# A change to a kernel

A Trainium2 kernel in raw Bass. Each change is traced through the code before it is run; then its result is given, and at the end why.

## The inputs

From the reference program:

~~~python
D_MODEL = 1024
BATCH = 1
SEQ = 256
DEPTH = 2
N_MIXERS = 4
Q_BLOCK = 128
GATHER_CHUNK = 16
MAX_POS_OFFSET = 4096
MLA_HEADS = 8
MLA_NOPE = 128
MLA_ROPE = 64
MLA_V = 128
MLA_Q_RANK = 256
MLA_KV_RANK = 256
ROPE_BASE = 10000.0
MOBA_HEADS = 8
MOBA_HD = 128
MOBA_BLOCK = 256
MOBA_TOPK = 3
NSA_HEADS = 8
NSA_GROUPS = 2
NSA_HD = 128
NSA_CMP_LEN = 32
NSA_CMP_STRIDE = 16
NSA_SEL_BLOCK = 64
NSA_SEL_TOPN = 16
NSA_WINDOW = 512
NSA_FORCE_BONUS = 100.0
SB_HEADS = 8
SB_HD = 128
D_FF = 2816
CONV_W = 3
LN_EPS = 1e-5
RMS_EPS = 1e-6
NEG = -1e30
TINY = 1e-30
DEEPNORM_ALPHA = (2 * DEPTH) ** 0.25
DEEPNORM_BETA = (8 * DEPTH) ** -0.25
HEAD_DIM = 64
A_Q_HEADS = 8
A_KV_HEADS = 2
A_GROUP = A_Q_HEADS // A_KV_HEADS
WINDOW = 128
BLOCK = 128
B_HEADS = 8
A_WIDTH = A_Q_HEADS * HEAD_DIM
A_KV_WIDTH = A_KV_HEADS * HEAD_DIM
B_WIDTH = B_HEADS * HEAD_DIM
ATTN_WIDTH = A_WIDTH + B_WIDTH
ATTN_IN = sum(ATTN_SPLITS)
REL_BUCKETS = 32
REL_MAX_EXACT = 16
REL_MAX_DIST = 128
LRU_BLOCKS = 8
def setup_inputs(seed=0):
    out = dict(first_inputs(seed))
    for name, value in second_inputs(seed + 1).items():
        if name != "x":
            out[name + "_2"] = value
    return out
def setup_inputs(seed=0):
    import zlib
    import numpy as np
    out = dict(_drawn_inputs(seed))
    spreads = {}
    factors = {'ffn_conv_b': 8.0,
     'mla_q_norm': 8.0,
     'mla_kv_norm': 8.0,
     'rel_bias_2': 8.0,
     'norm_g_2': 7.186,
     'ada_b_2': 3.603,
     'attn_sinks_2': 64.0,
     'attn_b_f_2': 4.105,
     'lru_conv_b_2': 6.17,
     'lru_w_a_2': 3.219,
     'lru_b_a_2': 64.0,
     'lru_b_x_2': 33.728}
    for name, (base, spread) in spreads.items():
        noise = np.random.default_rng([zlib.crc32(name.encode()), seed]).standard_normal(out[name].shape)
        drawn = base * np.exp(spread * noise) if base else spread * noise
        out[name] = __import__('jax').numpy.asarray(drawn.astype(out[name].dtype))
    for name, factor in factors.items():
        out[name] = (out[name] * factor).astype(out[name].dtype)
    return out
~~~

## The kernel

This version passes the check below. Parts that the changes do not touch are left out, as marked.

~~~python
from contextlib import ExitStack
import numpy as np
import concourse.bass as bass
from concourse import mybir
P = 128
D = 1024
KT = D // P
S = 256
QB = S // P
DFF = 2816
FT = DFF // P
FI = FT // 2
# ... lines 13 to 34 left out
RAW = 3
UNITS = 6
UL = 1024
AHEAD = UNITS - 1
MODRAW = 2
# ... lines 40 to 106 left out
    for m, pair in enumerate(((q[0], kv[0]), (kr[0], q[1]), (kr[1], kv[1]))):
# ... lines 108 to 169 left out
def build(nc, w, consts, out):
# ... lines 171 to 183 left out
    def unit0(*key):
        return 2 * chunk_of[key]
    landed, count = [], [0] * RAW
# ... lines 187 to 191 left out
    mod_landed, count = [], [0] * MODRAW
    for n, (_, _, parts) in enumerate(mods):
        if n in early:
            mod_landed.append(16)
        else:
            count[mod_slot[n]] += 16 * len(parts)
            mod_landed.append(count[mod_slot[n]])
    with ExitStack() as ctx:
# ... lines 200 to 202 left out
        def sem(name):
            if name not in sems:
                sems[name] = ctx.enter_context(nc.semaphore(name))
            return sems[name]
# ... lines 207 to 212 left out
        o_hi = sb("o_hi", [P, KT * S], F32R)
        o_lo = sb("o_lo", [P, KT * S], F32R)
# ... lines 215 to 217 left out
        qz = sb("qz", [P, KT * S])
        kk = sb("kk", [P, 12 * S])
        vv = sb("vv", [P, 2 * 12 * P])
        of = sb("of", [P, KT * S])
# ... lines 222 to 237 left out
        ebias = nc.dram_tensor("ebias", [8, SKEW, CAUSAL], F32, kind="Internal").ap()
        bank = [ctx.enter_context(nc.psum_tensor(f"bank{i}", [P, 512], F32)) for i in range(8)]
        def tiles(t, a, b):
            return t[:, a * S:b * S]
# ... lines 242 to 258 left out
        ident = const(C_ID, P)
# ... lines 260 to 264 left out
        modacc = [of[:, :] if g in (3, 5, 7) else kk[:, 8 * S:12 * S] if g == 2 else modsum[:, :] for g in range(NG)]
# ... lines 266 to 272 left out
        def qrows(t, h):
            return qz[:, t * D + 512 * h:t * D + 512 * h + 512]
        gain_row = [bias[:, 4 * S:8 * S], bias[:, 4 * S:8 * S], vv[:, 0:D], of[:, 0:D]]
        offset_row = [vv[:, 0:D], kk[:, 8 * S:12 * S], vv[:, D:2 * D], of[:, D:2 * D]]
# ... lines 277 to 281 left out
        last_unit = [unit0("mla_o", 3) + 1, unit0("ffo", 0, FI - 1) + 1, unit0("moba_o", 3) + 1,
                     unit0("ffo", 1, FI - 1) + 1, unit0("attn_o", 3) + 1, unit0("lru_o", 3) + 1]
# ... lines 284 to 316 left out
        def raw_unit(u):
            at = (u % 2) * unit_len[u - 1]
            return raw[:, u // 2 % RAW, at:at + unit_len[u]]
        HEAD = {"mla": 0, "moba": 8, "swa": 16, "fgt": 24}
        SCALE = {"mla": (NOPE + ROPE) ** -0.5, "moba": 128 ** -0.5, "swa": HD2 ** -0.5, "fgt": HD2 ** -0.5}
        turn_keys = [("moba_in", i) for i in range(12)] + [("f", 0), ("a_kv", 0)]
        turn_keys += [(n, m) for n in ("a_q", "b_q", "b_k", "b_v") for m in range(2)]
        turn_keys += [(n, m) for n in ("a_gate", "xr", "l_gate") for m in range(4)]
        turn_banks = [0, 1, 2, 3, 0, 1, 2, 3, 7, 4, 5, 6] + [0, 1, 2, 3, 4, 5, 6, 7, 4, 5] + [6, 7, 4, 5]
        turn_banks += [0, 1, 2, 3, 0, 1, 2, 3]
        turn_of = {key: n for n, key in enumerate(turn_keys)}
# ... lines 328 to 336 stand in the diff
        }
        gate_raw = [None, tiles(qz, 0, 2), tiles(qz, 2, 4), tiles(kk, 0, 2)]
        row_units = {"mla_o": 5, "moba_o": 4, "attn_o": 2, "lru_o": 0}
        gate_banks = [[(5, 6), (7, 3)], [(1, 5), (6, 7)]]
# ... lines 341 to 343 left out
        def first_slot(k):
            return modraw[:, k // 2, k % 2 * D:k % 2 * D + D] if k < 4 else (vv, of)[k // 2 - 2][:, k % 2 * D:k % 2 * D + D]
# ... lines 346 to 351 left out
        def _(sp):
            def weights(n, halves=range(2)):
                key, parts, width = chunks[n]
                if key[0] in paired:
                    for i in halves:
                        src = parts[i][0]
                        dst = raw_unit(2 * n + i).rearrange("p (k c) -> p k c", c=src.shape[2])
# ... lines 359 to 391 left out
            def free_chunk(n):
                if 2 * (n - RAW) < split0:
                    sp.wait_ge(sem("w_used"), 2 * (n - RAW) + 2)
                else:
                    sp.wait_ge(sem("w_lo_ready"), 2 * (n - RAW) + 2 - split0)
# ... lines 397 to 414 left out
        def _(pool):
# ... lines 416 to 438 left out
            def alibi_table(h):
                if h >= 2:
                    pool.wait_ge(sem("shifted"), 8 + h - 1)
                pool.tensor_scalar(alibi[h % 2], dist, -(2.0 ** -(h + 1)) / SCALE["moba"], None,
# ... lines 443 to 470 left out
        def _(pe):
            fold_n = [0]
            def start_unit(u):
                pe.wait_ge(sem("w_hi_ready"), u + 1 - split0)
                pe.wait_ge(sem("w_lo_ready"), u + 1 - split0)
            def start_whole(u):
                pe.wait_ge(sem(f"w_in{u // 2 % RAW}_{u % 2}"), landed[u // 2])
            def feature_product(dst, u, cut, a_hi, a_lo, first, last):
                pe.matmul(dst, cut(hi(u)), a_hi, start=first, stop=False, skip_group_check=True)
                pe.matmul(dst, cut(hi(u)), a_lo, start=False, stop=False, skip_group_check=True)
                return pe.matmul(dst, cut(lo(u)), a_hi, start=False, stop=last, skip_group_check=True)
            def token_product(dst, u, cut, a_hi, a_lo, first, last):
                pe.matmul(dst, a_hi, cut(hi(u)), start=first, stop=False, skip_group_check=True)
                pe.matmul(dst, a_hi, cut(lo(u)), start=False, stop=False, skip_group_check=True)
                return pe.matmul(dst, a_lo, cut(hi(u)), start=False, stop=last, skip_group_check=True)
# ... lines 486 to 490 left out
            def rising_product(dst, u, k, kt, width, step, e):
                a_hi, a_lo = tiles(h_hi, kt, kt + 1), tiles(h_lo, kt, kt + 1)
                parts = range(width // step)
                for f in parts:
                    at = k * width + f * step
                    out = dst[0:step, f * S:(f + 1) * S]
                    pe.matmul(out, hi(u)[:, at:at + step], a_hi, start=kt == 0 and f == 0, stop=False,
                              skip_group_check=True)
                    pe.matmul(out, lo(u)[:, at:at + step], a_hi, start=False, stop=False, skip_group_check=True)
                pe.wait_ge(sem("h_ready"), 8 * e - 8 + kt + 1)
                for f in parts:
                    at = k * width + f * step
                    out = dst[0:step, f * S:(f + 1) * S]
                    ins = pe.matmul(out, hi(u)[:, at:at + step], a_lo, start=False, stop=kt == KT - 1,
                                    skip_group_check=True)
                return ins
            def columns_unit(key, i, dst, a, width=256, e=None):
# ... lines 508 to 510 left out
                for k in range(4):
                    kt = 4 * i + k
                    if e is not None:
                        wait_high(e - 1, kt)
                        ins = rising_product(dst, u, k, kt, width, step, e)
                        continue
                    for f in range(width // step):
                        at = k * width + f * step
                        ins = feature_product(dst[0:step, f * S:(f + 1) * S], u, lambda r: r[:, at:at + step],
                                              tiles(a[0], kt, kt + 1), tiles(a[1], kt, kt + 1), kt == 0 and f == 0,
                                              kt == KT - 1)
# ... lines 522 to 525 left out
            def token_unit(key, i, dst):
                u = unit0(*key) + i
                start_unit(u)
                for k in range(4):
                    kt = 4 * i + k
                    for t in range(2):
                        at = kt * S + t * P
                        ins = token_product(dst[:, t * S:(t + 1) * S], u, lambda r: r[:, k * 256:(k + 1) * 256],
                                            h_hi[:, at:at + P], h_lo[:, at:at + P], kt == 0 and t == 0, kt == KT - 1)
# ... lines 535 to 548 left out
            def fold(g, b, parts=range(4)):
                pe.wait_ge(sem("mod_summed"), mod_end[g])
                for part in parts[:mod_width[g] // (4 * P)]:
# ... lines 552 to 555 left out
                        ins = pe.matmul(bank[b[n % len(b)]][:, :], ones[:, :], modacc[g][:, part * 512:part * 512 + 512],
                                        start=True, stop=True)
                    else:
                        for i in range(4):
                            at = (4 * part + i) * P
                            ins = pe.transpose(bank[b[n % len(b)]][:, i * P:(i + 1) * P], modacc[g][:, at:at + P], ident)
                    ins.then_inc(sem("fold_turned"), 1)
                    fold_n[0] += 1
            def keep_busy(count):
                for _ in range(count):
                    pe.matmul(bank[0][:, 0:S], o_hi[:, 0:P], tiles(o_hi, 0, 1), start=True, stop=True,
                              skip_group_check=True)
            def norm_turns(n):
                src = x if norm_src[n] == "x" else qz
                i, p = turn_index[n], norm_projection[n]
                pe.wait_ge(sem("fold_summed"), fold_n[0])
                keep_busy(5)
                pe.wait_ge(sem("acc_read"), 4 * p + 3)
                keep_busy(5)
                pe.wait_ge(sem("acc_read"), 4 * p + 4)
                keep_busy(5)
                if n == 4:
                    pe.wait_ge(sem("x_full"), 1)
                    keep_busy(8)
                    pe.wait_ge(sem("x_full"), 3)
                    keep_busy(8)
                    pe.wait_ge(sem("x_full"), 4)
                    keep_busy(8)
                    for half in range(2):
                        for t in range(2):
# ... lines 586 to 589 left out
                            for m in range(4 * half, 4 * half + 4):
                                ins = pe.transpose(h_slot(m)[:, t * P:(t + 1) * P],
                                                   src[:, t * D + m * P:t * D + (m + 1) * P], ident)
                                if t and m % 2:
                                    ins.then_inc(sem("xn_turned"), 1)
                    return
                for t in range(2):
                    if t:
                        pe.wait_ge(stage("offset_ready", n), 2 * order(n) + 2)
                        keep_busy(5)
                        pe.wait_ge(stage("rooted", n), 2 * order(n) + 2)
                        keep_busy(5)
                    for m in range(KT):
                        if m % 4 == 0:
                            if t:
                                pe.wait_ge(sem("xn_dve"), 2 * i + 1 + m // 4)
                            else:
                                pe.wait_ge(sem("xn_act"), 2 * i + 1 + m // 4)
                        if t == 0 and m % 2 == 0:
                            pe.wait_ge(sem("acc_read"), 4 * norm_projection[n] + m // 2 + 1)
                        ins = pe.transpose(h_slot(m)[:, t * P:(t + 1) * P], src[:, t * D + m * P:t * D + (m + 1) * P],
                                           ident)
                        if t and m % 2:
                            ins.then_inc(sem("xn_turned"), 1)
            def score(kind, scores, h):
                g = HEAD[kind] + h
# ... lines 616 to 619 left out
                for i, (q, k) in enumerate(ops):
                    pe.matmul(b[:, 0:P], q[:, 0:P], k[:, 0:P], start=i == 0, stop=i == len(ops) - 1,
                              skip_group_check=True)
                for i, (q, k) in enumerate(ops):
                    ins = pe.matmul(b[:, P:CAUSAL], q[:, P:S], k[:, 0:S], start=False, stop=i == len(ops) - 1,
                                    skip_group_check=True)
                ins.then_inc(sem("scores"), 1)
            def attention(kind, scores, value, pair, beside):
                h0 = HEAD[kind]
                for t in range(HEADS + 2):
                    if t + 1 < HEADS:
                        score(kind, scores, t + 1)
                    if 1 <= t <= HEADS:
                        g = h0 + t - 1
# ... lines 634 to 636 left out
                        for i in range(3):
                            ins = pe.transpose(bank[2][:, i * P:(i + 1) * P],
                                               prob[:, (g % SD) * CAUSAL + i * P:(g % SD) * CAUSAL + (i + 1) * P],
                                               ident)
                        ins.then_inc(sem("prob_turned"), 1)
                    if t >= 2:
                        h = t - 2
                        g = h0 + h
# ... lines 645 to 652 stand in the diff
                                  skip_group_check=True)
                        ins = pe.matmul(dst[:, P:S], value(h, 1), pt[:, S:CAUSAL], start=False, stop=True,
                                        skip_group_check=True)
# ... lines 656 to 688 stand in the diff
            def ffn(l):
                for i in range(FI + 1):
                    n = l * FI + i
                    if i < FI:
# ... lines 693 to 705 left out
                    if i:
                        u0 = unit0("ffo", l, i - 1)
                        pe.wait_ge(sem("ff_g_ready"), n)
                        slot = lambda u: 2 * ((n - 1) % 2) + u - u0
                        if i < FI:
                            for u in (u0, u0 + 1):
                                start_unit(u)
                                deferred = i == FI - 1 and u > u0
                                for t, h in BLOCKS[:3] if deferred else BLOCKS:
                                    ins = row_block(u, (o_hi, o_lo), slot(u), t, h, i == 1 and u == u0, False)
                                if not deferred:
                                    ins.then_inc(sem("w_used"), 1)
                        else:
                            for u in (u0, u0 + 1):
                                start_unit(u)
                            for t, h in BLOCKS[:3]:
                                for u in (u0, u0 + 1):
                                    ins = row_block(u, (o_hi, o_lo), slot(u), t, h, False, u > u0)
                                ins.then_inc(sem("acc_done"), 1)
                            held = 2 * ((n - 2) % 2) + 1
                            row_block(unit0("ffo", l, FI - 2) + 1, (o_hi, o_lo), held, 1, 1, False, False).then_inc(sem("w_used"), 1)
                            row_block(u0, (o_hi, o_lo), slot(u0), 1, 1, False, False).then_inc(sem("w_used"), 1)
                            row_block(u0 + 1, (o_hi, o_lo), slot(u0 + 1), 1, 1, False, True).then_inc(sem("w_used"), 1)
# ... lines 729 to 732 left out
            for m in range(KT):
                for t in range(2):
                    at = (m % 2) * S + t * P
                    ins = pe.transpose(bank[4 + m // 2][:, at:at + P], x[:, t * D + m * P:t * D + (m + 1) * P],
                                       ident)
# ... lines 738 to 745 left out
            def idle_turns(count):
                for i in range(count):
                    pe.transpose(bank[7][:, i % 4 * P:(i % 4 + 1) * P], ident, ident)
# ... lines 749 to 752 left out
            for j in range(2):
                for i in range(4):
                    at = (8 * j + i) * P
                    ins = pe.transpose(bank[2 + j][:, i * P:(i + 1) * P], modsum[:, at:at + P], ident)
                ins.then_inc(sem("first_turned"), 1)
            def mla_unit(u, dst, i, width=256):
                step = min(width, P)
                start_whole(u)
                for k in range(4):
                    kt = 4 * i + k
                    pe.wait_ge(sem("h_full"), kt + 1)
                    for f in range(width // step):
                        at = k * width + f * step
                        ins = pe.matmul(dst[0:step, f * S:(f + 1) * S], raw_unit(u)[:, at:at + step],
                                        tiles(hf, kt, kt + 1), start=kt == 0 and f == 0, stop=kt == KT - 1,
                                        skip_group_check=True)
# ... lines 769 to 810 left out
            def uq(j):
                u0 = unit0("uq", j)
                if j:
                    pe.wait_ge(sem("uq_copied"), 3)
                for u in (u0, u0 + 1):
                    start_whole(u)
                    kt = u - u0
                    for i in range(6):
                        ins = pe.matmul(bank[5 + i // 2][:, (i % 2) * S:(i % 2 + 1) * S],
                                        raw_unit(u)[:, i * P:(i + 1) * P], ranks[kt], start=kt == 0 and i % 2 == 0,
# ... lines 821 to 833 left out
            def ukv_unit(j, kt):
# ... lines 835 to 843 left out
                for h in range(4):
                    pe.matmul(key_bank[j][h // 2][:, (h % 2) * S:(h % 2 + 1) * S],
                              raw_unit(u)[:, h * 256:h * 256 + P], a, start=kt == 0 and h % 2 == 0, stop=kt == 1,
                              skip_group_check=True)
# ... lines 848 to 929 left out
            pe.transpose(bank[7][:, P:2 * P], mask[:, 0:P], ident).then_inc(sem("f_turned"), 1)
# ... lines 931 to 941 left out
            pe.matmul(bank[7][0:16, S + P:2 * S], f_log[:, 0:16], ones[:, :], start=True, stop=False,
                      skip_group_check=True)
            pe.matmul(bank[7][0:16, S + P:2 * S], f_log[:, 16:32], not_later, start=False, stop=True,
                      skip_group_check=True).then_inc(sem("f_summed"), 1)
# ... lines 946 to 1012 left out
        def _(act):
            nxt = [split0]
            def ahead(u):
                while nxt[0] <= min(u, NU - 1):
                    v = nxt[0]
                    act.wait_ge(sem(f"w_in{v // 2 % RAW}_{v % 2}"), landed[v // 2])
                    if v >= split0 + UNITS:
                        act.wait_ge(sem("w_used"), v - UNITS + 1)
                    act.activation(hi(v), raw_unit(v), ACT.Copy).then_inc(sem("w_hi_ready"), 1)
                    nxt[0] += 1
            def product(*key):
                u = unit0(*key) + 1
                ahead(u + AHEAD)
# ... lines 1026 to 1053 left out
            def normed(n, t, h):
# ... lines 1055 to 1057 left out
                else:
                    ins = act.activation(qrows(t, h), xrows(t, h), ACT.Copy, scale=nst(t, N_R))
                ins.then_inc(sem("xn_act"), 1)
            def evict(n):
                e, i = norm_h[n], turn_index[n]
                def high(m):
                    act.wait_ge(sem("h_evicted"), 8 * i + m + 1)
                    act.activation(tiles(h_hi, m, m + 1), tiles(hf, m, m + 1), ACT.Copy).then_inc(
# ... lines 1066 to 1118 left out
            def attention(kind, pair, first, beside=lambda t: None):
                h0 = HEAD[kind]
                sc = SCALE[kind]
                units = beside_units[kind]
                for t in range(-1, HEADS + 2):
                    first(t)
                    if 1 <= t <= HEADS:
                        g = h0 + t - 1
# ... lines 1127 to 1131 left out
                        act.activation(head_cols(probT, g % 2), bank[2][:, 0:CAUSAL], ACT.Copy).then_inc(
                            sem("probT_ready"), 1)
                    if t + 1 < HEADS:
                        g = h0 + t + 1
# ... lines 1136 to 1142 left out
                        if kind == "swa":
                            act.activation(st[:, 8:10], st[:, 2:4], ACT.Exp,
                                           bias=sinks[:, t + 1:t + 2]).then_inc(sem("sink_ready"), 1)
                    beside(t)
                    if t >= 2:
# ... lines 1148 to 1155 stand in the diff
                            act.activation(tiles(of, n, n + 1), bank[3][:, 0:S], ACT.Copy).then_inc(
                                sem("pair_read"), 1)
                    if t + 1 < HEADS:
                        g = h0 + t + 1
# ... lines 1160 to 1162 left out
                        act.activation(p[:, 0:P], p[:, 0:P], ACT.Copy, scale=st[:, 6:7]).then_inc(
                            sem("prob_part"), 1)
                        act.activation(p[:, P:CAUSAL], p[:, P:CAUSAL], ACT.Copy, scale=st[:, 7:8]).then_inc(
                            sem("prob_ready"), 1)
                    if t in units:
                        ahead(units[t] + AHEAD)
            def ffn(l):
                w2, cb = pcol[f"conv_w{l}"], pcol[f"conv_b{l}"]
                for i in range(FI):
# ... lines 1172 to 1190 left out
                    act.activation(tiles(o_hi, s, s + 2), tiles(gated, s, s + 2), ACT.Copy).then_inc(
# ... lines 1192 to 1203 left out
            for b, rows in ((1, PB[1]), (2, PB[2]), (0, PB[0]), (3, PB[3]), (4, PB[4])):
# ... lines 1205 to 1208 left out
                for name, n in rows:
                    s = srcs[name]
                    if name in ("c", "c_2"):
                        at += n
                        continue
# ... lines 1214 to 1219 left out
            for m in range(4):
                act.wait_ge(sem("x_turned"), 2 * m + 2)
                act.activation(tiles(qz, 2 * m, 2 * m + 2), bank[4 + m][:, :], ACT.Copy).then_inc(sem("x_copied"), 1)
            act.wait_ge(sem("params_turned"), 1)
            for b, rows in enumerate(PB):
                n = sum(r[1] for r in rows)
                act.activation(cols[:, b * P:b * P + n], bank[b // 4][:, (b % 4) * P:(b % 4) * P + n],
                               ACT.Copy).then_inc(sem("cols_ready"), 1)
            def first_rows(i):
                act.wait_ge(sem("first_coefs"), i + 1)
                for m in range(4 * i, 4 * i + 4):
                    act.activation(tiles(hf, m, m + 1), tiles(qz, m, m + 1), ACT.Identity, bias=lncol[:, 8 + m:9 + m],
# ... lines 1232 to 1236 left out
            act.activation(probT[0:8, 0:2 * S], bank[3][0:8, :], ACT.Copy, scale=1 / SCALE["swa"]).then_inc(
# ... lines 1238 to 1248 left out
            act.activation(tiles(kk, 4, 5)[0:64, :], bank[2][0:64, 0:S], ACT.Copy).then_inc(sem("kr_copied"), 1)
# ... lines 1250 to 1255 left out
            def ukv_out(j):
                for i, b in enumerate(((0, 1), (4, 5))[j]):
                    act.activation(tiles(kk, 4 * j + 2 * i, 4 * j + 2 * i + 2), bank[b][:, :], ACT.Copy).then_inc(
                        sem("ukv_copied"), 1)
                for t, b in enumerate(((2, 4), (6, 7))[j]):
                    at = (t * 12 + 4 * j) * P
                    act.activation(vv[:, at:at + 4 * P], bank[b][:, :], ACT.Copy).then_inc(sem("ukv_copied"), 1)
            for j in range(2):
                act.wait_ge(sem("w_used"), unit0("uq", j) + 2)
                act.activation(tiles(qz, 4 * j, 4 * j + 2), bank[5][:, :], ACT.Copy).then_inc(sem("uq_copied"), 1)
                act.activation(tiles(qz, 4 * j + 2, 4 * j + 4), bank[6][:, :], ACT.Copy).then_inc(sem("uq_copied"), 1)
                if j:
                    act.wait_ge(sem("q_rotated"), 1)
                act.activation(tiles(of, 4, 6), bank[7][:, :], ACT.Copy).then_inc(sem("uq_copied"), 1)
# ... lines 1270 to 1276 left out
            attention("mla", False, mla_first)
# ... lines 1278 to 1288 left out
            def moba_out(i):
# ... lines 1290 to 1297 left out
                act.activation(dst, src, ACT.Copy).then_inc(sem("turn_read"), 1)
# ... lines 1299 to 1324 left out
            act.activation(tiles(kk, 8, 10), b[:, :], ACT.Copy).then_inc(sem("turn_read"), 1)
            for m in range(2):
                b = turned(("a_q", m))
                act.activation(tiles(qz, 2 * m, 2 * m + 2), b[:, :], ACT.Copy).then_inc(sem("turn_read"), 1)
            def b_out(name, m):
                b = bank_of[(name, m)]
                if name == "b_q":
                    act.activation(tiles(qz, 4 + 2 * m, 6 + 2 * m), b[:, :], ACT.Copy).then_inc(sem("turn_read"), 1)
                if name == "b_k":
                    dst = grid(kk[:, (4 + 4 * m) * S:(8 + 4 * m) * S], 2)
                    act.activation(dst[:, :, 0:S], grid(b[:, :], 2), ACT.Copy, scale=half[0]).then_inc(
                        sem("bk_low"), 1)
                    act.activation(dst[:, :, S:2 * S], grid(b[:, :], 2), ACT.Copy, scale=half[1]).then_inc(
# ... lines 1338 to 1360 left out
            def mixed_high(m):
                act.wait_ge(sem("head_gated"), m + 1)
                act.activation(tiles(o_hi, 2 * m, 2 * m + 2), tiles(of, 2 * m, 2 * m + 2), ACT.Copy).then_inc(
                    sem("o_hi_ready"), 1)
# ... lines 1365 to 1367 left out
            def fgt_first(t):
                if t in (2, 4, 6):
                    m = t // 2
                    act.wait_ge(sem("w_used"), unit0("a_gate", 1) + t)
                    act.activation(gate_raw[m], bank_of[("a_gate", m)][:, :], ACT.Copy).then_inc(
# ... lines 1373 to 1398 left out
            def branch_high(m):
                act.wait_ge(sem("xc_full"), 2 * m + 2)
                act.activation(tiles(o_hi, 2 * m, 2 * m + 2), tiles(kk, 2 * m, 2 * m + 2), ACT.Copy).then_inc(
                    sem("xc_hi"), 1)
            def decay(i):
                a, b = 4 * i, 4 * i + 4
                act.wait_ge(sem("rate_ready"), 4 * i + 4)
                act.activation(tiles(bias, a, b), tiles(qz, a, b), ACT.Tanh).then_inc(sem("rate_tanh"), 1)
                act.wait_ge(sem("rate_tanh"), i + 1)
                act.activation(tiles(of, a, b), tiles(qz, a, b), ACT.Exp, scale=2.0).then_inc(sem("decay_exp"), 1)
                act.wait_ge(sem("decay_exp"), 2 * i + 1)
                act.activation(tiles(qz, a, b), tiles(qz, a, b), ACT.Exp).then_inc(sem("decay_exp"), 1)
# ... lines 1411 to 1427 left out
            def gated_high(m):
                act.wait_ge(sem("l_gated"), m + 1)
                act.activation(tiles(o_hi, 2 * m, 2 * m + 2), tiles(kk, 2 * m, 2 * m + 2), ACT.Copy).then_inc(
                    sem("o_hi_ready"), 1)
# ... lines 1432 to 1459 left out
            def out_rows(t, count):
                act.wait_ge(sem("gained"), count)
                act.wait_ge(stage("recip_ready", 6), 2 * order(6) + t + 1)
                act.activation(qrows(t, 1), gained_rows(t, 1), ACT.Copy, scale=nst(t, N_R)).then_inc(sem("out_act"), 1)
# ... lines 1464 to 1475 left out
        def _(dve):
# ... lines 1477 to 1483 left out
            def ahead(u):
                while nxt[0] <= min(u, NU - 1):
                    v = nxt[0]
                    dve.wait_ge(sem("w_hi_ready"), v + 1 - split0)
                    dve.tensor_tensor(lo(v), raw_unit(v), hi(v).bitcast(F32), ALU.subtract).then_inc(
# ... lines 1489 to 1554 left out
            def out_projection(name, after=lambda i: None):
                u0 = unit0(name, 0)
# ... lines 1557 to 1690 left out
            def attention(kind, pair, bias_of, beside=lambda t: None, after=lambda t: None):
                h0 = HEAD[kind]
                units = beside_units[kind]
                for t in range(-1, HEADS + 2):
                    h = t + 1
                    g = h0 + h
                    st = stat[:, (g % SD) * 12:(g % SD + 1) * 12]
                    if h < HEADS:
# ... lines 1699 to 1702 left out
                        if kind == "moba":
# ... lines 1704 to 1711 left out
                        if kind == "swa":
                            link(dve.tensor_scalar(st[:, 10:12], st[:, 0:2], SCALE[kind], sinks[:, h:h + 1],
# ... lines 1714 to 1716 left out
                        else:
                            dve.tensor_scalar(st[:, 2:4], st[:, 0:2], -SCALE[kind], None, ALU.mult).then_inc(
                                sem("shifted"), 1)
                    beside(t)
                    if t in units:
                        ahead(units[t] + AHEAD - 1)
                    if h < HEADS:
                        dve.wait_ge(sem("exped"), 2 * g + 2)
                        if kind == "swa":
# ... lines 1726 to 1734 stand in the diff
            def entry(l):
                if l == 0:
                    coefficients(2, mod8(4, 0), mod8(4, 1), pcol["ln_g"][:, 8:16], pcol["ln_b"][:, 8:16])
                else:
                    coefficients(4, mod8(7, 0), mod8(7, 1), pcol["norm_g"][:, 0:8])
            def ffn(l):
                w01 = pcol[f"conv_w{l}"]
                for i in range(FI):
# ... lines 1743 to 1762 left out
                    dve.tensor_tensor(tiles(o_lo, s, s + 2), tiles(gated, s, s + 2),
                                      tiles(o_hi, s, s + 2).bitcast(F32), ALU.subtract).then_inc(
# ... lines 1765 to 1855 left out
            link(dve.tensor_scalar(tiles(of, 6, 7), tiles(kk, 7, 8), half[0], None, ALU.mult))
            dve.tensor_scalar(tiles(of, 7, 8), tiles(kk, 7, 8), half[1], None, ALU.mult).then_inc(
                sem("kr_ready"), 1)
            def rotate(j):
                dve.wait_ge(sem("q_swapped"), j + 1)
                link(dve.tensor_tensor(grid(tiles(kk, 8, 10), 2), grid(tiles(of, 4, 6), 2), row_times(cos, 2),
# ... lines 1862 to 1864 left out
                dve.tensor_tensor(tiles(of, 2 * j, 2 * j + 2), tiles(kk, 8, 10), tiles(kk, 10, 12),
# ... lines 1866 to 1885 left out
            attention("mla", False, causal, mla_beside, mla_after)
# ... lines 1887 to 1890 left out
            out_projection("mla_o", after_mla)
# ... lines 1892 to 1904 left out
            attention("moba", False, lambda t: (alibi[t % 2][:, 0:P], alibi[t % 2][:, P:CAUSAL]), after=moba_after)
# ... lines 1906 to 1909 left out
            out_projection("moba_o", after_moba)
# ... lines 1911 to 1960 left out
            def mixed(m):
# ... lines 1962 to 1967 left out
                dve.tensor_tensor(tiles(of, 2 * m, 2 * m + 2), tiles(of, 2 * m, 2 * m + 2), gate,
                                  ALU.mult).then_inc(sem("head_gated"), 1)
            def o_low(src, m, count):
                dve.wait_ge(sem("o_hi_ready"), count + m + 1)
                dve.tensor_tensor(tiles(o_lo, 2 * m, 2 * m + 2), tiles(src, 2 * m, 2 * m + 2),
# ... lines 1973 to 1979 stand in the diff
                if t == 6:
                    fold(9, (6, 7))
                    coefficients(5, mod8(9, 0), mod8(9, 1), pcol["norm_g"][:, 8:16])
                if t in (7, 9):
                    modulate(1)
# ... lines 1985 to 1996 stand in the diff
            link(dve.scalar_tensor_tensor(small[:, 80:88], small[:, 56:64], 2.0, small[:, 80:88], ALU.mult, ALU.add))
            link(dve.tensor_scalar(lam8, small[:, 80:88], -LRU_C, None, ALU.mult))
            def after_attention(i):
                if i >= 2:
                    modulate(1)
            out_projection("attn_o", after_attention)
# ... lines 2003 to 2006 left out
            def xc_low(m):
                dve.wait_ge(sem("xc_hi"), m + 1)
                dve.tensor_tensor(tiles(o_lo, 2 * m, 2 * m + 2), tiles(kk, 2 * m, 2 * m + 2),
                                  tiles(o_hi, 2 * m, 2 * m + 2).bitcast(F32), ALU.subtract).then_inc(
                                      sem("xc_ready"), 1)
            def branch(m):
                u = unit0("xr", m) + 1
                ahead(u + AHEAD - 2)
# ... lines 2015 to 2030 left out
            def rates(i):
                for k in range(4):
                    n = 4 * i + k
                    dve.wait_ge(sem("rg_read"), 8 * i + k + 1)
                    dve.tensor_scalar(tiles(qz, n, n + 1), tiles(qz, n, n + 1), lam8[:, n:n + 1], None,
                                      ALU.mult).then_inc(sem("rate_ready"), 1)
            def ratio(i):
                a, b = 4 * i, 4 * i + 4
                dve.wait_ge(sem("decay_exp"), 2 * i + 2)
                dve.scalar_tensor_tensor(tiles(of, a, b), tiles(of, a, b), 1.0, tiles(bias, a, b), ALU.add,
                                         ALU.mult).then_inc(sem("ratio_ready"), 1)
            def scans(i):
# ... lines 2043 to 2045 left out
                link(dve.tensor_tensor(tiles(vv, a, b), tiles(vv, a, b), tiles(of, a, b), ALU.mult))
                for n in range(a, b):
                    dve.tensor_tensor_scan(tiles(bias, n, n + 1), tiles(qz, n, n + 1), tiles(vv, n, n + 1), 0.0,
# ... lines 2049 to 2055 left out
            ahead(unit0("xr", 0) + 1 + AHEAD)
# ... lines 2057 to 2059 left out
            ahead(unit0("xr", 1) + 1 + AHEAD)
            modulate(1)
            xc_low(1)
            ahead(unit0("l_gate", 0) + AHEAD)
# ... lines 2064 to 2067 left out
            ahead(unit0("xr", 2) + 1 + AHEAD)
            branch(3)
            xc_low(3)
            ahead(unit0("xr", 3) + 1 + AHEAD)
            modulate(1)
            scans(0)
            modulate(1)
            ahead(unit0("l_gate", 1) + AHEAD)
            rates(1)
            ahead(unit0("wax", 1) + 1 + AHEAD)
            ratio(1)
# ... lines 2079 to 2093 stand in the diff
                                  ALU.mult).then_inc(sem("gained"), 1)
            dve.wait_ge(sem("final_in"), 16)
            block_sum(5, 0, False)
            dve.wait_ge(sem("z_ready"), 21)
            gained(0, 0)
# ... lines 2099 to 2118 left out
def kernel(**inputs):
# ... lines 2120 to 2123 left out
    for name in INPUTS:
        a = np.ascontiguousarray(inputs[name])
        arrays[f"in_{name}"] = a
        w[name] = nc.dram_tensor(f"in_{name}", a.shape, mybir.dt.from_np(a.dtype), kind="ExternalInput").ap()
    table = constants()
    arrays["in_constants"] = table
    consts = nc.dram_tensor("in_constants", table.shape, F32, kind="ExternalInput").ap()
    out = nc.dram_tensor("out_x", (1, S, D), F32, kind="ExternalOutput").ap()
# ... lines 2132 to 2134 left out
~~~

## The check

Each version is built for the chip and then run in the instruction-level simulator with its race detector on. The run must end, and the outputs must be finite and agree with the reference within bounds. A version can fail by a data race, a semaphore race, a deadlock, NaN or inf, wrong values, a read of memory that it has not written, or a refusal by the build. The simulator fills memory that was never written with NaN and refuses most reads of bytes that still belong to an earlier tile.

## Change 1, to the kernel above

~~~diff
--- before.py
+++ after.py
@@ -328,9 +328,9 @@
         bank_of = {key: bank[b] for key, b in zip(turn_keys, turn_banks)}
         turn_before = {key: max([i + 1 for i in range(n) if turn_banks[i] == turn_banks[n]], default=0)
                        for n, key in enumerate(turn_keys)}
-        split0 = unit0("mla_o", 0)
+        split0 = unit0("mla_o", 3) + 2
         beside_units = {
-            "mla": {t: split0 + t + 1 - AHEAD for t in range(-1, 9)},
+            "mla": {},
             "moba": {t: unit0("moba_in", 9) + t for t in range(6)} | {t: unit0("moba_o", 0) + t - 6 for t in range(6, 10)},
             "swa": {t: unit0("b_q", 0) + t for t in range(10)},
             "fgt": {t: unit0("a_gate", 1) + t for t in range(6)} | {t: unit0("attn_o", 0) + t - 7 for t in (7, 8)},
@@ -645,8 +645,10 @@
                         pe.wait_ge(sem("probT_ready"), g + 1)
                         if pair and h >= 2 and h % 2 == 0:
                             pe.wait_ge(sem("pair_read"), outs0[kind] + h // 2)
-                        if not pair and h:
-                            pe.wait_ge(sem("o_ready"), g)
+                        if kind == "mla" and h:
+                            pe.wait_ge(sem("o_full"), h)
+                        if kind == "moba" and h:
+                            pe.wait_ge(sem("o_ready"), h)
                         dst = bank[3][:, 0:S]
                         pt = head_cols(probT, g % 2)
                         pe.matmul(dst, value(h, 0), pt[:, 0:S], start=not (pair and h % 2), stop=False,
@@ -656,33 +658,43 @@
                         ins.then_inc(sem("head_out"), 1)
                     beside(t)
             outs0 = {"mla": 0, "moba": 8, "swa": 0, "fgt": 4}
-            heads = {"mla_o": [kt + 1 for kt in range(KT)], "moba_o": [8 + kt + 1 for kt in range(KT)],
-                     "attn_o": [16 + kt // 2 + 1 for kt in range(KT)],
-                     "lru_o": [20 + kt // 2 + 1 for kt in range(KT)]}
+            heads = {"moba_o": [kt + 1 for kt in range(KT)], "attn_o": [8 + kt // 2 + 1 for kt in range(KT)],
+                     "lru_o": [12 + kt // 2 + 1 for kt in range(KT)]}
             def row_block(u, a, k, t, h, first, last):
                 return token_product(bank[4 + 2 * t + h][:, :], u, lambda r: r[:, 512 * h:512 * h + 512],
                                      a[0][:, k * S + t * P:k * S + (t + 1) * P],
                                      a[1][:, k * S + t * P:k * S + (t + 1) * P], first, last)
             BLOCKS = [(0, 0), (0, 1), (1, 0), (1, 1)]
+            def start_row(name, kt):
+                u = unit0(name, 0) + kt
+                if name == "mla_o":
+                    start_whole(u)
+                    pe.wait_ge(sem("o_full"), kt + 1)
+                else:
+                    start_unit(u)
+                    pe.wait_ge(sem("o_ready"), heads[name][kt])
+            def head_block(name, kt, t, h):
+                u = unit0(name, 0) + kt
+                if name == "mla_o":
+                    return pe.matmul(bank[4 + 2 * t + h][:, :], tiles(qz, kt, kt + 1)[:, t * P:(t + 1) * P],
+                                     raw_unit(u)[:, 512 * h:512 * h + 512], start=kt == 0, stop=kt == KT - 1,
+                                     skip_group_check=True)
+                return row_block(u, (o_hi, o_lo), kt, t, h, kt == 0, kt == KT - 1)
             def row_unit(name, kt):
-                u = unit0(name, 0) + kt
-                start_unit(u)
-                pe.wait_ge(sem("o_ready"), heads[name][kt])
+                start_row(name, kt)
                 for t, h in BLOCKS:
-                    ins = row_block(u, (o_hi, o_lo), kt, t, h, kt == 0, False)
+                    ins = head_block(name, kt, t, h)
                 ins.then_inc(sem("w_used"), 1)
             def out_projection(name, g=None, parts=range(4)):
-                u0 = unit0(name, 0)
                 for kt in range(row_units[name], KT - TAIL):
                     row_unit(name, kt)
                 if g is not None:
                     fold(g, (0, 1), parts)
                 for kt in range(KT - TAIL, KT):
-                    start_unit(u0 + kt)
-                    pe.wait_ge(sem("o_ready"), heads[name][kt])
+                    start_row(name, kt)
                 for t, h in BLOCKS:
                     for kt in range(KT - TAIL, KT):
-                        ins = row_block(u0 + kt, (o_hi, o_lo), kt, t, h, False, kt == KT - 1)
+                        ins = head_block(name, kt, t, h)
                         if (t, h) == BLOCKS[-1] and kt < KT - 1:
                             ins.then_inc(sem("w_used"), 1)
                     ins.then_inc(sem("w_used" if (t, h) == BLOCKS[-1] else "acc_done"), 1)
@@ -1148,8 +1160,12 @@
                         h = t - 2
                         if not pair:
                             act.wait_ge(sem("head_out"), h0 + h + 1)
-                            act.activation(tiles(o_hi, h, h + 1), bank[3][:, 0:S], ACT.Copy).then_inc(
-                                sem("o_hi_ready"), 1)
+                            if kind == "mla":
+                                act.activation(tiles(qz, h, h + 1), bank[3][:, 0:S], ACT.Copy).then_inc(
+                                    sem("o_full"), 1)
+                            else:
+                                act.activation(tiles(o_hi, h, h + 1), bank[3][:, 0:S], ACT.Copy).then_inc(
+                                    sem("o_hi_ready"), 1)
                         elif h % 2:
                             act.wait_ge(sem("head_out"), h0 + h + 1)
                             n = h // 2 + (4 if kind == "fgt" else 0)
@@ -1726,9 +1742,9 @@
                             dve.wait_ge(sem("sink_ready"), h + 1)
                             link(dve.tensor_tensor(st[:, 4:6], st[:, 4:6], st[:, 8:10], ALU.add))
                         dve.reciprocal(st[:, 6:8], st[:, 4:6]).then_inc(sem("inverse_ready"), 1)
-                    if t >= 2 and not pair:
+                    if t >= 2 and kind == "moba":
                         o = t - 2
-                        dve.wait_ge(sem("o_hi_ready"), h0 + o + 1)
+                        dve.wait_ge(sem("o_hi_ready"), o + 1)
                         dve.tensor_tensor(tiles(o_lo, o, o + 1), bank[3][:, 0:S], tiles(o_hi, o, o + 1).bitcast(F32),
                                           ALU.subtract).then_inc(sem("o_ready"), 1)
                     after(t)
@@ -1973,7 +1989,7 @@
                                   tiles(o_hi, 2 * m, 2 * m + 2).bitcast(F32), ALU.subtract).then_inc(
                                       sem("o_ready"), 1)
             mixed(0)
-            o_low(of, 0, 16)
+            o_low(of, 0, 8)
             def fgt_after(t):
                 if t in (0, 2, 4):
                     modulate(1)
@@ -1985,12 +2001,12 @@
                 if t == 7:
                     mixed(1)
                 if t == 8:
-                    o_low(of, 1, 16)
+                    o_low(of, 1, 8)
                     mixed(2)
             attention("fgt", True, causal, after=fgt_after)
             mixed(3)
-            o_low(of, 2, 16)
-            o_low(of, 3, 16)
+            o_low(of, 2, 8)
+            o_low(of, 3, 8)
             dve.wait_ge(sem("lam_exp"), 1)
             log1p(small[:, 56:64], lex, (small[:, 64:72], small[:, 72:80]))
             link(dve.tensor_scalar(small[:, 80:88], lam, -1.0, 0.0, ALU.mult, ALU.max))
@@ -2079,15 +2095,15 @@
             ahead(unit0("l_gate", 2) + AHEAD)
             gated_rows(0)
             gated_rows(1)
-            o_low(kk, 0, 20)
-            o_low(kk, 1, 20)
+            o_low(kk, 0, 12)
+            o_low(kk, 1, 12)
             ahead(unit0("l_gate", 2) + 1 + AHEAD)
             scans(1)
             ahead(unit0("l_gate", 3) + AHEAD)
             for m in (2, 3):
                 gated_rows(m)
             for m in (2, 3):
-                o_low(kk, m, 20)
+                o_low(kk, m, 12)
             out_projection("lru_o", lambda i: fold(10, (0, 1)) if i == 2 else None)
             def gained(t, h):
                 dve.tensor_tensor(gained_rows(t, h), xrows(t, h), final_row[:, 512 * h:512 * h + 512],
~~~

### Trace

1. Hunks in order.
   - `split0` goes from `unit0("mla_o", 0)` to `unit0("mla_o", 3) + 2`, and `beside_units["mla"]` becomes empty.
   - PE guards on `bank[3]`: mla waits on `o_full`, moba on `o_ready` rebased to `h`.
   - `heads` drops `mla_o`, and the other thresholds fall by 8. `start_row` and `head_block` are added. For mla the operands are `qz` and `raw_unit(u)` instead of `o_hi`, `o_lo` and the split units.
   - ACT copies an mla head from `bank[3]` to `tiles(qz, h, h + 1)` and increments `o_full`. Only moba copies to `o_hi` there.
   - The DVE low part is made for moba only, and its wait loses `h0`.
   - The `o_low` counts go 16 to 8 and 20 to 12.

2. Unit numbering. `mla_o` has chunks 0 to 3 with two units each. Let u0 be its first unit; then the new `split0` is u0+8, which is even. `start_whole(u)` waits `w_in{u // 2 % RAW}_{u % 2}` against `landed[u // 2]`, as the earlier whole units do. A `raw_unit` of 1024 columns sliced `512 * h:512 * h + 512` gives 512 fp32 output columns, one 2 KiB bank. The PSUM page of the Trainium skill allows that. Both operands are fp32 SBUF, so the form is legal.

3. Is a raw slot overwritten while PE reads it? `free_chunk(n)` with `2 * (n - RAW) < split0` waits `w_used` for `2 * (n - RAW) + 2`. For the last mla chunk, `2 * (n - RAW)` = u0+6 and the wait is u0+8. For the next, `2 * (n - RAW)` = u0+8 and the other branch waits `w_lo_ready` ≥ 2. `row_unit` increments `w_used` once per unit. In the tail each kt < 7 increments in the last block, and kt = 7 increments after it. The total is eight, each after the unit's last read, so the slots are protected.

4. Do the split slots start correctly? `nxt = [split0]`, the PE waits use `u + 1 - split0`, and ACT's guard begins at `split0 + UNITS`. Unit v = u0+8 is first and needs ready count 1. At v = u0+14 the guard is `w_used` ≥ u0+9, the release of the slot's previous unit, u0+8. The indexing agrees.

5. Can conversion ahead deadlock with mla_o? v = u0+12 lies in a chunk whose load waits `w_used` ≥ u0+8, the whole projection. PE's mla rows need only `o_full` and raw weights, and ACT finishes all eight `o_full` in `attention`, where `units` is now empty. A fold inside the projection also waits `mod_summed`; its mla call and the DVE order beside it are left out. The printed lines close no cycle.

6. `bank[3]` in mla. For h = 0 there is no wait on either side of the change. For h = 1 PE waits `o_full` ≥ 1, for h = 4 it waits ≥ 4, for h = 7 ≥ 7. ACT's copy of the previous head raises exactly that count. DVE no longer reads a head's output from the bank in mla, so the one ACT reader of that output is covered. For moba h = 0, all mla copies precede the tail's `start_row`, which waits `o_full` ≥ 8, and PE is in order.

7. Does writing `qz` tile h destroy a live query? `uq` copies set 0 into tiles 0 to 3 and set 1 into tiles 4 to 7, four heads each, consistent with one head per tile. The copy of head 0 runs at t = 2 after `head_out` ≥ 1; score 0 was issued earlier on PE, and the tensor page of the Trainium skill says matmuls complete in program order. Head 7 is copied at t = 9 under `head_out` ≥ 8. The score operand lines are left out, but the tiles match.

8. Is `qz` rewritten while the projection reads it? In its printed branch, `normed` writes `qrows(t, h)` from `xrows(t, h)` with the scale `nst(t, N_R)`, a statistic of a whole row. For t = 1 it needs blocks (1,0) and (1,1), so the tail is finished. For t = 0 it covers tiles 0 to 3. Rows before the tail finish before the first `acc_done`; `TAIL` is not printed. No overlap follows from the printed lines.

9. Renumbered counts. Moba makes 8 `o_hi_ready` and 8 `o_ready`. DVE waits `o + 1`, from 1 to 8, and `heads["moba_o"]` runs 1 to 8. `o_low(of, m, 8)` waits 9 to 12 and attn_o waits 9 to 12. `o_low(kk, m, 12)` waits 13 to 16 and lru_o waits 13 to 16. All agree.

10. Which other code relied on the removed writes? `o_hi` and `o_lo` were filled during mla attention. A reader remains: `keep_busy` issues `pe.matmul(bank[0][:, 0:S], o_hi[:, 0:P], tiles(o_hi, 0, 1), ...)`. `norm_turns(n)` calls `keep_busy(5)` after `fold_summed`, again after `acc_read` ≥ `4 * p + 3`, and again after ≥ `4 * p + 4`. With p = 0, the mla projection, these run after mla_o and before the first ffn. Who has now written `o_hi[:, 0:256]`?

11. The printed writers of `o_hi` are moba's copy, ffn's `tiles(o_hi, s, s + 2)`, `mixed_high`, `branch_high` and `gated_high`. All need a product that comes after the first norm turns, and ffn(0) takes its input from those turns. Before the change, mla head 0 wrote tile 0, exactly the columns read. Early idling uses `idle_turns` on `ident`. No printed line fills `o_hi` earlier, though buffer views and set-up lines are left out. The read thus meets unwritten, NaN-filled bytes; the product in `bank[0]` is a dummy.

12. Ranking. Slots, banks and counts close. The orphaned read of `o_hi` in `keep_busy` occurs on every schedule unless a left-out line writes it. A cycle around the mla fold is only possible. The forecast is a refused read of unwritten SBUF in the norm after mla_o.

Verdict before the run: it reads memory that it has not written, or goes out of bounds (chance of passing: 30 in 100).

### Result

The version read memory that it had not written, or went out of bounds.

~~~text
RuntimeError: Attempt to read data for sbuf tensor o_hi (id: 12) accessed memory that's uninitialized
~~~

## Trying a fix

Steps 10 and 11 found this fault: the message's `o_hi`, whose 12 is a tensor id, is the operand of `keep_busy` in the norm after mla_o. The dummy product needs an operand already written; `ident` serves, as in `idle_turns`, without restoring a copy of a head.

~~~diff
--- before.py
+++ after.py
@@ -564,5 +564,5 @@
             def keep_busy(count):
                 for _ in range(count):
-                    pe.matmul(bank[0][:, 0:S], o_hi[:, 0:P], tiles(o_hi, 0, 1), start=True, stop=True,
+                    pe.matmul(bank[0][:, 0:P], ident, ident, start=True, stop=True,
                               skip_group_check=True)
             def norm_turns(n):
~~~

`ident` already feeds transposes before this norm, so every call of `keep_busy` now reads written bytes. The dummy still starts its group in `bank[0]` and covers only a part of the former columns. No semaphore count or allocation changes. The remaining risk is a second fault hidden behind the early stop, chiefly `qz` being overwritten during the projection or an unseen reader of `o_hi`; the printed order makes both unlikely. Chance of passing: 84 in 100.

The patched version passed the check.

The run confirms that this read of `o_hi` was the only fault the check met; the patched version was not run on a chip. The patch cures it: every `keep_busy` call now multiplies written bytes. It keeps the whole change and adds no wait. It gives up the 256-column dummy for one of 128 columns, in later norms too, where the `o_hi` read was already sound.

## Why change 1 failed

The rule, that unwritten memory may as a rule not be read, comes from the check and its message. Before the change, mla head 0's copy to `tiles(o_hi, 0, 1)` wrote exactly the columns that the dummy product reads, and the mla projection's waits on `o_ready` put that write before the first norm.

On a chip the dummy would multiply stale bytes into `bank[0]`. It has no `then_inc`, and no printed line uses its result. The PSUM page of the Trainium skill says that a `first_mm` write clears the bits and overwrites, so later groups that start afresh are unaffected. The chip is likely unharmed (not run).

The trace in hindsight. The forecast was right. Steps 10 and 11 decided it, by asking who had written `o_hi[:, 0:256]` once the mla copy went elsewhere. The counts of steps 3, 4 and 9 hold. Step 10 took p = 0 for norm 0 from an unprinted `norm_projection`, and it omitted the two later `keep_busy(5)` calls in the t = 1 pass, which the edit inside `keep_busy` covers as well. Steps 5, 7, 8 and 11 rested partly on left-out lines. The failing result alone already speaks against the fold cycle of step 5, since PE reaches `keep_busy` only after the fold and the wait on `fold_summed`. The patched version, which leaves the fold and weight waits alone, ran to its end and shows no such cycle in the simulator.

To carry over. When a change moves a buffer's first write to another buffer, list every remaining reader of the old one, including dummy matmuls that only keep an engine busy, and find who writes those columns before the first read.
